# A change to a kernel

A Trainium2 kernel in raw Bass. Each change is traced through the code before it is run; then its result is given, and at the end why.

## The inputs

From the reference program:

~~~python
D_MODEL = 1024
BATCH = 1
SEQ = 256
DEPTH = 2
HEAD_DIM = 64
ROPE_DIM = HEAD_DIM // 4
ROPE_THETA = 500000.0
NORM_EPS = 1e-6
Q_BLOCK = 128
D_FF = 4 * D_MODEL
A_HEADS = 8
A_NOPE = HEAD_DIM - ROPE_DIM
A_KV_RANK = 256
IDX_HEADS = 8
IDX_DIM = 64
TOPK_MAX = 256
B_HEADS = 8
C_HEADS = 16
C_KV_GROUPS = 2
C_HPG = C_HEADS // C_KV_GROUPS
CMP_LEN = 32
CMP_STRIDE = 16
CMP_HIDDEN = 2 * HEAD_DIM
SEL_LEN = 64
SEL_N_MAX = 16
WINDOW = 512
N_BRANCH = 3
FORCE_SCORE = 1e4
AB_WIDTHS = (A_HEADS * HEAD_DIM, A_KV_RANK, ROPE_DIM, IDX_HEADS * IDX_DIM, IDX_DIM, IDX_HEADS,
             B_HEADS * HEAD_DIM, B_HEADS * HEAD_DIM, B_HEADS * HEAD_DIM, B_HEADS)
AB_IN = sum(AB_WIDTHS)
C_WIDTHS = (C_HEADS * HEAD_DIM,) + (C_KV_GROUPS * HEAD_DIM,) * 6 + (C_HEADS * N_BRANCH,)
C_IN = sum(C_WIDTHS)
MIX_WIDTH_AB = (A_HEADS + B_HEADS) * HEAD_DIM
MIX_WIDTH_C = C_HEADS * HEAD_DIM
N_EVEN = (DEPTH + 1) // 2
N_ODD = DEPTH // 2
DEPTH_2 = 1
N_MIXERS = 2
EXPAND = 2
EPS = 1e-6
def setup_inputs(seed=0):
    out = dict(first_inputs(seed))
    for name, value in second_inputs(seed + 1).items():
        if name != "x":
            out[name + "_2"] = value
    return out
def setup_inputs(seed=0):
    import zlib
    import numpy as np
    out = dict(_drawn_inputs(seed))
    spreads = {}
    factors = {'a_kv_norm': 8.0,
     'a_kidx_norm': 3.246,
     'c_b_gate': 4.165,
     'c_pe_k': 21.963,
     'c_pe_v': 8.0,
     'l0_norm_g_2': 3.899,
     'l0_q_norm_g_2': 8.0,
     'l0_k_norm_g_2': 8.0,
     'l0_lam_q1_2': 8.0,
     'l0_lam_k1_2': 8.0,
     'l0_lam_q2_2': 32.544,
     'l0_lam_k2_2': 26.04,
     'l0_head_norm_g_2': 23.799}
    for name, (base, spread) in spreads.items():
        noise = np.random.default_rng([zlib.crc32(name.encode()), seed]).standard_normal(out[name].shape)
        drawn = base * np.exp(spread * noise) if base else spread * noise
        out[name] = __import__('jax').numpy.asarray(drawn.astype(out[name].dtype))
    for name, factor in factors.items():
        out[name] = (out[name] * factor).astype(out[name].dtype)
    return out
~~~

## The kernel

This version passes the check below. Parts that the changes do not touch are left out, as marked.

~~~python
from contextlib import ExitStack
import numpy as np
import concourse.bass as bass
from concourse import mybir
F32 = mybir.dt.float32
F32R = mybir.dt.float32r
ALU = mybir.AluOpType
ACT = mybir.ActivationFunctionType
AX = mybir.AxisListType
P = 128
SEQ = 256
T = SEQ // P
D = 1024
KD = D // P
DFF = 4096
HD = 64
ROPE = 16
HALF = ROPE // 2
SCALE = HD ** -0.5
# ... lines 20 to 29 left out
C_HEADS = 16
CG = 2
HPG = C_HEADS // CG
# ... lines 33 to 36 left out
N_CMP = (SEQ - CMP_LEN) // CMP_STRIDE + 1
NJ = CMP_LEN // 2
# ... lines 39 to 49 left out
GW = 512
# ... lines 51 to 61 left out
U_CQ = U_C + 4
U_CMP = U_CQ + 4
# ... lines 64 to 90 left out
C_BM = C_CM + T * N_CMP
C_SLOPE = C_BM + HPG
C_HALF = C_SLOPE + L_HEADS
# ... lines 94 to 104 stand in the diff
    c = np.zeros((P, C_ALL), np.float32)
    q = np.arange(P)
    c[:, C_ID:C_ID + P] = np.eye(P)
# ... lines 108 to 112 left out
    for t, k0, nk in ((0, 0, P), (1, P, SEQ)):
# ... lines 114 to 119 left out
        seen = ends[None, :] <= tok[:, None]
# ... lines 121 to 134 left out
        self.eng, self.sem, self.n = eng, sem, 0
# ... lines 136 to 143 left out
    i, before = step
    return at(before * per + n, i, per)
def program(nc, x, stream, consts_d, cols_d, rows_d, sel_d, out):
    with ExitStack() as ctx:
        def sb(name, shape, dt=F32):
            return ctx.enter_context(nc.sbuf_tensor(name, shape, dt))
        def sem(name):
            return ctx.enter_context(nc.semaphore(name))
# ... lines 152 to 156 left out
        xh, xl = xhl[:, :, 0, :], xhl[:, :, 1, :]
        Y = sb("Y", [P, T, AB_IN])
        QK = sb("QK", [P, 21, SEQ])
# ... lines 160 to 163 left out
        col = sb("col", [P, COL_ALL])
# ... lines 165 to 183 left out
        st = sb("st", [P, 160])
# ... lines 185 to 195 left out
        acc = [ctx.enter_context(nc.psum_tensor(f"acc{i}", [P, 512], F32)) for i in range(4)]
        pair = [ctx.enter_context(nc.psum_tensor(f"pair{i}", [P, 512], F32)) for i in range(2)]
        ptp = ctx.enter_context(nc.psum_tensor("ptp", [P, 512], F32))
        misc = ctx.enter_context(nc.psum_tensor("misc", [P, 512], F32))
# ... lines 200 to 202 left out
        w_hi, w_lo, w_used = sem("w_hi"), sem("w_lo"), sem("w_used")
# ... lines 204 to 210 left out
        z_turned, z_act, z_dve = sem("z_turned"), sem("z_act"), sem("z_dve")
# ... lines 212 to 214 left out
        roped = sem("roped")
        a_stat, a_rstd = sem("a_stat"), sem("a_rstd")
# ... lines 217 to 223 stand in the diff
        s_scored, s_peaked, s_exped = sem("s_scored"), sem("s_peaked"), sem("s_exped")
        s_turned, s_copied, s_mixed = sem("s_turned"), sem("s_copied"), sem("s_mixed")
# ... lines 226 to 249 left out
        TK = ((0, 0, P), (1, P, SEQ))
# ... lines 251 to 268 left out
        def pe_group(pe, g, u0, n, w, k0=0, block_b=None, free=None, after=None, ready=None, close=True):
            for uu in range(n):
# ... lines 271 to 289 left out
                last.then_inc(w_used, 1)
                if after is not None:
                    after(uu)
        def pe_turn_block(pe, b, src, ccs=range(4)):
# ... lines 294 to 303 left out
        def pe_turn_z(pe, z, blocks, bank=None):
            bank = pair[z % 2] if bank is None else bank
            for c, tiles in enumerate(blocks):
                for t in range(T):
                    last = nc.tensor.transpose(bank[:, c * SEQ + t * P:c * SEQ + (t + 1) * P],
                                               tiles[t], ident)
            last.then_inc(z_turned, 1)
        def pe_scores(m, qi, ki, half, keys=None, moff=0):
            b = slice(64 * half, 64 * half + 64)
            for t, k0, nk in TK:
                last = nc.tensor.matmul(pair[m % 2][:, k0:k0 + nk], QK[b, qi, t * P:(t + 1) * P],
                                        QK[b, ki, 0:nk], start=True, stop=keys is None,
                                        skip_group_check=True)
# ... lines 317 to 333 left out
        def act_split(act, u, i=None):
            act.wait_ge(landed[u % RAW], at(16 * (u // RAW + 1), i, 16 * UPS // RAW))
            if u >= SPLIT:
                act.wait_ge(w_used, at(u - SPLIT + 1, i, UPS))
            nc.scalar.activation(wh[:, u % SPLIT, :], raw[:, u % RAW, :], ACT.Copy).then_inc(w_hi, 1)
        def dve_split(dve, u, i=None):
            dve.wait_ge(w_hi, at(u + 1, i, UPS))
            nc.vector.tensor_tensor(wl[:, u % SPLIT, :], raw[:, u % RAW, :],
                                    wh[:, u % SPLIT, :].bitcast(F32), ALU.subtract).then_inc(w_lo, 1)
        def act_turn_block(act, b, gain=None, ccs=range(4), k0=0):
            for cc in ccs:
# ... lines 345 to 347 left out
                src = pair[q % 2][:, :].rearrange("p (c s) -> p c s", c=2)
                if gain is None:
                    last = nc.scalar.activation(dst, src, ACT.Copy)
                else:
                    for c in range(2):
                        last = nc.scalar.activation(dst[:, c, :], src[:, c, :], ACT.Copy,
                                                    scale=col[:, gain + 2 * cc + c:gain + 2 * cc + c + 1])
                last.then_inc(hi_out, 1)
        def dve_turn_block(dve, b, gain=None, ccs=range(4), k0=0):
            for cc in ccs:
# ... lines 358 to 361 left out
                src = pair[q % 2][:, :].rearrange("p (c s) -> p c s", c=2)
# ... lines 363 to 380 left out
        def evac(eng, g, u_end, t, dst, scale, w, i=None, view=None):
            eng.wait_ge(w_used, at(u_end, i, UPS))
            src = acc[2 * (g % 2) + t][:, 0:w]
            if view is not None:
                src = view(src)
            if t == 0:
                nc.scalar.activation(dst, src, ACT.Copy, scale=scale[:, 0:1]).then_inc(ev_act, 1)
            else:
                nc.vector.tensor_scalar(dst, src, scale[:, 1:2], None, ALU.mult).then_inc(ev_dve, 1)
# ... lines 390 to 408 left out
        def head_pairs(c0, n=2):
# ... lines 410 to 415 left out
        AB_Z = ((pair[0], head_pairs(AQI)), (pair[1], head_pairs(AQI + 2 * P)),
                (ptp, [[kid[:, t, a, :] for t in range(T)] for a in range(2)]),
                (pair[0], head_pairs(AQ)), (pair[1], head_pairs(AQ + 2 * P)),
                (ptp, ka_pairs(0)), (misc, ka_pairs(2)),
                (pair[0], head_pairs(BQ)), (pair[1], head_pairs(BQ + 2 * P)),
                (ptp, head_pairs(BK)), (misc, head_pairs(BK + 2 * P)))
# ... lines 422 to 428 stand in the diff
        NZ_C = (len(c_blocks) + 1) // 2
        Z_L = Z_C + NZ_C
        def z_out(z, n, dst, scale=None, bank=None):
            bank = pair[z % 2] if bank is None else bank
            d, s = dst.rearrange("p c s -> p (c s)"), bank[:, 0:n * SEQ]
            if z % 2 == 0:
                ins = nc.scalar.activation(d, s, ACT.Copy, scale=1.0 if scale is None else scale)
            elif scale is None:
                ins = nc.vector.tensor_copy(d, s)
            else:
                ins = nc.vector.tensor_scalar(d, s, scale, None, ALU.mult)
            ins.then_inc((z_act, z_dve)[z % 2], 1)
        def z_free(eng, z):
            if z >= 2:
                eng.wait_ge((z_act, z_dve)[z % 2], z // 2)
# ... lines 444 to 457 left out
        kct = sml[:, 310:310 + CG * N_CMP]
        gx, gy = hr[0:CG * N_CMP, 0, :], hr[0:CG * N_CMP, 1, :]
        gk = sml[:, 450:480]
        gvr = hq[:, 0, 0:HPG * N_CMP]
# ... lines 462 to 485 left out
        def o_block(s, hd):
            return KD + 4 * (s % 2) + hd
        def o_bank(s, hd):
            return ptp[:, 0:SEQ] if s < FAST else (misc[:, SEQ:], pair[0][:, 0:SEQ], pair[1][:, 0:SEQ], pair[0][:, 0:SEQ])[hd]
        def o_turn_at(s):
            return (10, 12, 13, 15)
        block = ctx.enter_context(nc.Block())
# ... lines 493 to 500 stand in the diff
        def c_pt(st, a):
            return (pt, pt2)[st % 2][:, a, :]
# ... lines 503 to 509 left out
        def _(sp):
# ... lines 511 to 533 left out
        def _(pe):
            mm = nc.tensor.matmul
            def blocks(z0, blks, js, ready):
                for j in js:
                    ready(j)
                    z_free(pe, z0 + j)
                    pe_turn_z(pe, z0 + j, blks[2 * j:2 * j + 2])
# ... lines 541 to 543 left out
            def output_and_turn(g, u0, b, h0, behind):
                pe_group(pe, g, u0, 4, GW, block_b=b, after=behind)
                def turn(uu):
# ... lines 547 to 553 left out
            def mlp(f0, u0, b, h0, next_b, next_h0):
                def up(f, u, i=None, blocks_k=range(KD)):
# ... lines 556 to 569 left out
                    if blocks_k[-1] == KD - 1:
                        last.then_inc(w_used, 1)
# ... lines 572 to 581 left out
                def down(f, u, i=None):
                    down_ready(f, u, i)
                    down_part(f, u, 0)
                    down_part(f, u, 1).then_inc(w_used, 1)
# ... lines 586 to 589 left out
                for k in range(4):
                    mm(acc[k][:, :], zero[0:1, 0:P], zero[0:1, :], start=True, stop=False,
                       skip_group_check=True)
# ... lines 593 to 603 left out
                down_part(FT - 2, u, 1).then_inc(w_used, 1)
                down_part(FT - 1, u + 1, 1, (0,))
                turn_h(next_b, next_h0, 0)
                down_part(FT - 1, u + 1, 1, (1,)).then_inc(w_used, 1)
# ... lines 608 to 632 left out
            def forget_sums():
# ... lines 634 to 638 left out
                mm(misc[0:8, 384:512], lsg[:, 1, :], tri, start=False, stop=True,
                   skip_group_check=True).then_inc(pe_prep, 1)
# ... lines 641 to 650 left out
            def scores(st, q, keys, bias):
                if st >= 2:
                    pe.wait_ge(s_exped, 2 * (st - 1))
                banks = [c_bank(st, t).rearrange("p (a k) -> p a k", a=2) for t in range(T)]
                for t in range(T):
                    mm(banks[t], q[:, t * P:(t + 1) * P], keys[:, :, 0:(t + 1) * P],
                       start=True, stop=False, skip_group_check=True)
                for t in range(T):
                    bias(banks[t], t).then_inc(s_scored, 1)
            def causal(bank, t):
                return mm(bank[:, :, t * P:(t + 1) * P], idr[:, :], mskr[:, :, :], start=False, stop=True,
                          skip_group_check=True)
# ... lines 663 to 676 left out
            def ab_scores(st):
                if st < FOX:
                    def bias(bank, t):
                        n = (t + 1) * P
                        for a in range(2):
                            mm(bank[:, a, :], selr[:, 2 * st + a, :], decay[:, 0:n], start=False, stop=False,
                               skip_group_check=True)
                        return causal(bank, t)
                    scores(st, QK[:, B_QB + st, :], fox_keys(2 * st, 2), bias)
                else:
                    def bias(bank, t):
                        k0, n = TK[t][1:]
# ... lines 689 to 713 left out
            def between(u):
# ... lines 715 to 726 left out
                if u == U_KV + 1:
                    pe.wait_ge(z_act, 2)
                    pe.wait_ge(z_dve, 1)
# ... lines 730 to 747 left out
                if u == U_KB + 3:
                    pe.wait_ge(ev_act, left(G_KB))
                    pe.wait_ge(ev_dve, left(G_KB))
                    pe.wait_ge(z_act, 3)
                    pe.wait_ge(z_dve, 2)
# ... lines 753 to 761 left out
                if u == U_VB + 2:
# ... lines 763 to 765 left out
                    pe.wait_ge(z_act, 4)
                    pe.wait_ge(z_dve, 3)
# ... lines 768 to 783 left out
            def ab_output(uu):
# ... lines 785 to 787 left out
                if uu == 1:
                    pe.wait_ge(s_scaled, STEPS_AB)
# ... lines 790 to 792 left out
            def turn_compress(uu):
                if uu == 1:
                    pe.wait_ge(kv_doubled, 4)
                    for bank, v in ((ptp, kcd), (misc, vcd)):
                        for g in range(CG):
# ... lines 798 to 801 left out
                    last.then_inc(pe_prep, 1)
            pe_group(pe, G_C, U_C, 4, CQ, block_b=3, after=lambda uu: turn_rest(3, H_AB, uu))
# ... lines 804 to 810 stand in the diff
                u = U_CMP + k
                pe.wait_ge(w_lo, u + 1)
                for j in range(8):
                    ws = slice(j * P, (j + 1) * P)
                    c0 = (kv * NJ + uu * 8 + j) * CG * N_CMP
                    cs = slice(c0, c0 + CG * N_CMP)
                    last = mm3(misc[0:CG * N_CMP, kv * P:(kv + 1) * P], xw_h[:, cs], xw_l[:, cs],
                               wh[:, u % SPLIT, ws], wl[:, u % SPLIT, ws],
                               uu == 0 and j == 0, uu == 1 and j == 7)
                last.then_inc(w_used, 1)
                if k >= 2:
                    query_blocks(k - 2)
            def compressed(uu):
                n = CG * N_CMP
                if uu == 1:
                    pe.wait_ge(dve_prep, 8)
                    for kv in range(2):
                        last = nc.tensor.transpose(misc[:, 256 + kv * n:256 + (kv + 1) * n],
                                                   gy[:, kv * P:(kv + 1) * P], ident[0:n, 0:n])
                    last.then_inc(pe_prep, 1)
                if uu == 2:
# ... lines 832 to 845 stand in the diff
                if 0 <= it - 2 < STEPS_C:
# ... lines 847 to 854 stand in the diff
                if 0 <= it - 2 < STEPS_C:
                    turn_p(STEPS_AB + it - 2, 1)
                if 3 <= it < STEPS_C:
                    mix(STEPS_AB + it - 3, c_values(it - 3))
                if it == 3:
                    pe.wait_ge(q_roped, 6)
                    for j in (3, 4):
                        pe_turn_z(pe, Z_C + j, c_blocks[2 * j:2 * j + 2], acc[j - 1])
# ... lines 863 to 875 stand in the diff
                    pe.wait_ge(dve_prep, 11)
                    for k in range(4):
                        last = nc.tensor.transpose(acc[3][0:HPG * N_CMP, k * P:(k + 1) * P],
                                                   pc[:, k * HPG * N_CMP:(k + 1) * HPG * N_CMP], ident)
                    last.then_inc(pe_prep, 1)
                for at_it, t, half in ((10, 0, 1), (10, 1, 1), (12, 0, 0), (13, 1, 0)):
                    if it == at_it:
# ... lines 883 to 887 left out
                        mm(acc[2 + t][:, :], pct[:, k * P:(k + 1) * P], vcb[:, :],
                           start=True, stop=True, skip_group_check=True).then_inc(pe_prep, 1)
# ... lines 890 to 901 stand in the diff
            pe_group(pe, G_C + 3, U_CQ2, 4, GW, after=first_steps)
            for it in range(2, STEPS_C + 2):
                c_iter(it)
                if it == STEPS_C:
                    pe.wait_ge(dve_prep, 14)
                if it >= STEPS_C:
# ... lines 908 to 910 left out
            def c_output(uu):
# ... lines 912 to 915 left out
                if uu == 1:
                    pe.wait_ge(c_added, STEPS_C)
# ... lines 918 to 928 left out
            def l_scores(s, hd):
                if hd == 0:
                    pe.wait_ge(z_act, z_count(s, 2))
                    pe.wait_ge(z_dve, z_count(s, 3))
# ... lines 933 to 940 left out
            def l_mix(s, hd):
# ... lines 942 to 947 left out
                pe_pv(misc, pt[:, hd % 2, :], lambda c: Y[:, c, v0:v0 + VDIM], VDIM).then_inc(l_pv_done, 1)
# ... lines 949 to 960 left out
            def l_turn_heads(s, j0):
# ... lines 962 to 964 left out
                else:
                    pe.wait_ge(z_act, z_count(s, 0))
                    pe.wait_ge(z_dve, z_count(s, 1))
                for j in (j0, j0 + 1):
                    src = (j // 2) * GW + (j % 2) * 2 * P
# ... lines 970 to 1053 left out
        def _(act):
            s_ = nc.scalar
# ... lines 1056 to 1068 left out
            def exponentials(st):
# ... lines 1070 to 1073 left out
                for t in range(T):
                    act.wait_ge(s_peaked, 2 * st + t + 1)
                    for a in range(2):
                        n = (t + 1) * P
                        c0 = t * 2 * P + a * n
# ... lines 1079 to 1121 left out
            for cc in range(4):
# ... lines 1123 to 1126 left out
                for c in range(2):
                    k = 2 * cc + c
                    last = s_.activation(xh[:, k, :], opening[cc][:, c * SEQ:(c + 1) * SEQ], ACT.Copy,
                                         scale=col[:, G_ATTN0 + k:G_ATTN0 + k + 1])
# ... lines 1131 to 1139 left out
            def turned_out(z, dst, scale=1.0):
                act.wait_ge(z_turned, z + 1)
                s_.activation(dst.rearrange("p c s -> p (c s)"), AB_Z[z][0][:, :], ACT.Copy,
                              scale=scale).then_inc(z_act, 1)
            def even_keys(z, dst):
                act.wait_ge(z_turned, z + 1)
                s_.activation(dst, AB_Z[z][0][:, :].rearrange("p (c s) -> p c s", c=2), ACT.Copy,
                              scale=cst[:, C_HALF:C_HALF + 1]).then_inc(pad_act, 1)
            for u in range(U_ABO):
# ... lines 1149 to 1163 left out
                if u == U_QI + 1:
                    act.wait_ge(dve_prep, 1)
                    s_.activation(fe, fe, ACT.Exp, scale=-1.0).then_inc(act_c, 1)
                    act.wait_ge(act_c, 1)
                    s_.activation(fe, fe, ACT.Ln, bias=1.0).then_inc(act_prep, 1)
                if u == U_QI + 2:
                    act.wait_ge(c_turned, 1)
                    for c in range(2):
                        last = s_.activation(xh[:, KD + c, :], ptp[:, c * SEQ:(c + 1) * SEQ], ACT.Copy,
                                             scale=col[:, G_KVN + c:G_KVN + c + 1])
# ... lines 1174 to 1213 left out
            act.sem_inc(z_act, 2)
# ... lines 1215 to 1222 left out
            s_.activation(sml[:, 300:302], sml[:, 300:302], ACT.Exp).then_inc(lam_done, 1)
# ... lines 1224 to 1229 left out
            s_.activation(gate, gate, ACT.Tanh, scale=0.5).then_inc(act_prep, 1)
            split(U_CQ + 1 + LEAD)
            split(U_CQ + 2 + LEAD)
            act.wait_ge(dve_mid, 1)
# ... lines 1234 to 1243 stand in the diff
            for uu in range(1, 4):
                split(U_CK + uu + LEAD)
# ... lines 1246 to 1254 stand in the diff
                if 0 <= it - 2 < STEPS_C:
                    p_first(STEPS_AB + it - 2)
                if it - 1 < STEPS_C:
                    exponentials(STEPS_AB + it - 1)
                if it >= STEPS_C:
                    act_turn_block(act, 4, ccs=(it - STEPS_C,))
# ... lines 1261 to 1268 stand in the diff
                if it == 11:
# ... lines 1270 to 1275 stand in the diff
            act_sumsq(act, N_F, apart=True)
            for u in range(2):
# ... lines 1278 to 1299 left out
            def l_output_high(s, hd):
                act.wait_ge(l_o_turned, HPS * s + hd + 1)
                s_.activation(xh[:, o_block(s, hd), :], o_bank(s, hd), ACT.Copy, scale=gain_col).then_inc(l_o_hi, 1)
# ... lines 1303 to 1319 left out
            def project(s, u):
# ... lines 1321 to 1327 left out
                if u in (4, 8):
# ... lines 1329 to 1331 left out
                    s_.activation(spare(j), Y[:, :, j * GW:(j + 1) * GW], ACT.Square).then_inc(l_squared, 1)
                if u == (16 if s > 0 else 15):
                    act.wait_ge(ev_act, E0 + 4 * s + 4)
                    act.wait_ge(ev_dve, E0 + 4 * s + 4)
                    s_.activation(spare(2), Y[:, :, 3 * GW:4 * GW], ACT.Tanh, scale=0.5).then_inc(l_z_tanh, 1)
                for k, v in enumerate(z_turn_at(s)):
                    if u == v + 1:
                        j = 2 * k
                        act.wait_ge(z_turned, Z_L + 4 * s + j + 1)
# ... lines 1341 to 1363 left out
        def _(pool):
# ... lines 1365 to 1390 left out
            for t in range(T):
                g.tensor_copy(ka[:, t, :, 0:ROPE], Y[:, t, AKR:AKR + ROPE].unsqueeze(1)
                              .broadcast_to([P, 8, ROPE])).then_inc(roped, 1)
            pool.wait_ge(a_stat, 1)
            pc_.link(pool_rsqrt(rr(S_CKV), ss(S_CKV), KV_RANK, pc_.link))
            pool_rsqrt(rr(S_KI), ss(S_KI), HD, pc_.link).then_inc(a_rstd, 1)
# ... lines 1397 to 1403 left out
            def coefficients(st):
                pool.wait_ge(s_exped, 2 * st + 2)
                return g.tensor_tensor(c_stat(rs, st), c_stat(su, st),
                                       mone[:, 0:1].unsqueeze(2).broadcast_to([P, 2, T]), ALU.pow)
            for it in range(STEPS_AB):
# ... lines 1409 to 1416 stand in the diff
                    pool.wait_ge(ev_act, left(G_C + 1))
                    pool.wait_ge(ev_dve, left(G_C + 1))
                else:
                    pool.wait_ge(k_roped, 2)
                for t in range(T):
                    v = Y[:, t, c0:c0 + P].rearrange("p (g d) -> p g d", g=CG)
                    g.tensor_copy(dst[:, t].rearrange("p (g a) d -> p g a d", g=CG),
                                  v.unsqueeze(2).broadcast_to([P, CG, 2, HD])).then_inc(kv_doubled, 1)
            pool.wait_ge(dve_prep, 6)
            for it in range(STEPS_C + 3):
# ... lines 1427 to 1430 left out
                if it < STEPS_C:
                    s_ = STEPS_AB + it
# ... lines 1433 to 1436 left out
                if st >= 0:
                    pool.wait_ge(s_scaled, STEPS_AB + st + 1)
# ... lines 1439 to 1469 left out
            def table(s, hd):
# ... lines 1471 to 1474 left out
                g.tensor_tensor(tab(hd), dist, cst[:, c:c + 1].broadcast_to([P, KEYS]), ALU.mult).then_inc(l_table, 1)
# ... lines 1476 to 1503 left out
        def _(dve):
# ... lines 1505 to 1512 left out
            def residual_group(g, u0, n, half, i=None, ahead=True, scale=None):
# ... lines 1514 to 1516 left out
                dve.wait_ge(w_used, at(u0 + n, i, UPS))
                for t in range(T):
                    hs = h[:, t, half * 512:(half + 1) * 512]
                    if scale is None:
                        v_.tensor_tensor(hs, acc[2 * (g % 2) + t][:, :], hs, ALU.add).then_inc(h_done, 1)
# ... lines 1522 to 1524 left out
            def peaks(st):
                for t in range(T):
                    dve.wait_ge(s_scored, 2 * st + t + 1)
# ... lines 1528 to 1611 left out
            def idx_sums(y):
                dve.wait_ge(idx_relu, y + 1)
                for a in range(2):
# ... lines 1615 to 1617 left out
                    for t, k0, nk in TK:
                        c0 = t * 2 * P + a * nk
# ... lines 1620 to 1630 left out
            def turned_out(z, dst, scale=None):
# ... lines 1632 to 1635 left out
                else:
                    v_.tensor_scalar(d, AB_Z[z][0][:, :], scale, None, ALU.mult).then_inc(z_dve, 1)
            def odd_keys(z, dst):
                dve.wait_ge(z_turned, z + 1)
# ... lines 1640 to 1642 left out
            for u in range(U_ABO):
# ... lines 1644 to 1655 left out
                if u == U_QI + 2:
                    dve.wait_ge(act_prep, 1)
                    v_.scalar_tensor_tensor(out=lsg, in0=fl, scalar=0.0, in1=fe, op0=ALU.min,
                                            op1=ALU.subtract).then_inc(dve_prep, 1)
# ... lines 1660 to 1669 left out
                if u == U_QA + 1:
# ... lines 1671 to 1675 left out
                    v_.tensor_copy(kid[:, :, 1, HD:P], kid[:, :, 0, 0:HD]).then_inc(dve_prep, 1)
                if u == U_QA + 2:
                    dve.wait_ge(pe_prep, 1)
                    ch.link(v_.tensor_scalar(decay[0:B_HEADS, :], misc[0:B_HEADS, 256:512], -1.0, None, ALU.mult))
                    v_.scalar_tensor_tensor(out=decay[LOW:LOW + B_HEADS, :], in0=misc[0:B_HEADS, 256:512], scalar=-1.0,
                                            in1=decay[0:B_HEADS, :].bitcast(F32), op0=ALU.mult,
                                            op1=ALU.subtract).then_inc(decay_set, 1)
                    dve.wait_ge(decay_set, 1)
                    dve.sem_inc(dve_prep, 1)
                    v_.tensor_copy(idr[:, :], ident).then_inc(masks_set, 1)
                    v_.tensor_copy(mskr[:, :, :], caus[:, 0:P].unsqueeze(1).broadcast_to([P, 2, P])).then_inc(masks_set, 1)
# ... lines 1687 to 1734 left out
            dve.sem_inc(z_dve, 2)
# ... lines 1736 to 1742 left out
                dve_turn_block(dve, 3, G_ATTN1, (2 + uu,))
                split(U_C + uu + LEAD)
            dve.wait_ge(lam_done, 2)
# ... lines 1746 to 1751 stand in the diff
            dve.wait_ge(rstd_done, 3)
            evac(dve, G_C, U_C + 4, 1, Y[:, 1, 0:CQ], rr(N_A1), CQ)
# ... lines 1754 to 1764 left out
            for kv, bank in enumerate((ptp, misc)):
                for g in range(CG):
                    for a in range(2):
# ... lines 1768 to 1771 left out
                        c0 = kv * NJ * CG * N_CMP
# ... lines 1773 to 1780 left out
            v_.tensor_tensor(xw_l[:, :], xw[:, :], xw_h[:, :].bitcast(F32), ALU.subtract).then_inc(dve_prep, 1)
# ... lines 1782 to 1784 left out
            split(U_CMP + LEAD)
            dve.wait_ge(dve_prep, 7)
            dve.wait_ge(ev_act, left(G_C + 2))
            dve.wait_ge(ev_dve, left(G_C + 2))
# ... lines 1789 to 1796 stand in the diff
            ch.link(v_.tensor_scalar(gy, gy, 0.044715, 1.0, ALU.mult, ALU.add))
            v_.tensor_tensor(gy, gy, gx, ALU.mult).then_inc(dve_mid, 1)
# ... lines 1799 to 1805 left out
            v_.tensor_scalar(gk, misc[:, 256:256 + n], 0.5, None, ALU.mult)
            v_.tensor_scalar(gvr.rearrange("p (i c) -> p i c", c=n),
                             misc[:, 256 + n:256 + 2 * n].unsqueeze(1).broadcast_to([P, HPG // CG, n]), 0.5,
                             None, ALU.mult).then_inc(dve_prep, 1)
            split(U_CK + 2 + LEAD)
# ... lines 1811 to 1822 stand in the diff
            dve.wait_ge(ev_act, left(G_C + 3))
# ... lines 1824 to 1833 stand in the diff
            pct_t = [pc[:, t * NH * N_CMP:(t + 1) * NH * N_CMP].rearrange("p (h n) -> p h n", n=N_CMP)
                     for t in range(T)]
            pcall = pc[:, :].rearrange("p (h n) -> p h n", n=N_CMP)
            cm3 = cmx.rearrange("p (t h) -> p t h", t=T)
            over_keys = cmx.unsqueeze(2).broadcast_to([P, T * NH, N_CMP])
# ... lines 1839 to 1842 left out
            for it in range(STEPS_C + 2):
# ... lines 1844 to 1847 left out
                if 0 < it - 2 < STEPS_C:
                    p_second(STEPS_AB + it - 2)
                if it >= 3:
                    c_scaled(it - 3)
                if it >= STEPS_C:
                    dve_turn_block(dve, 4, ccs=(it - STEPS_C,))
# ... lines 1854 to 1861 stand in the diff
                                               .rearrange("p (h n) -> p h n", n=N_CMP),
                                               cst[:, C_CB + t * N_CMP:C_CB + (t + 1) * N_CMP].unsqueeze(1)
                                               .broadcast_to([P, NH, N_CMP]), ALU.add)
# ... lines 1865 to 1867 left out
                    v_.tensor_tensor(pcall, pcall, over_keys, ALU.subtract).then_inc(dve_mid, 1)
# ... lines 1869 to 1875 left out
                if it == 9:
                    dve.wait_ge(pe_prep, 6)
                    v_.tensor_copy(pct[:, :], acc[3][0:HPG * N_CMP, :]).then_inc(dve_prep, 1)
                if it in (12, 13):
                    t = it - 12
                    dve.wait_ge(pe_prep, 9 + t)
                    dve.wait_ge(c_added, 8)
# ... lines 1883 to 1888 stand in the diff
            for t in range(T):
                dve.wait_ge(sq_done, 5 + t)
# ... lines 1891 to 1945 left out
            def l_output_low(s, hd):
                dve.wait_ge(l_o_hi, HPS * s + hd + 1)
                k = o_block(s, hd)
                v_.scalar_tensor_tensor(out=xl[:, k, :], in0=o_bank(s, hd), scalar=gain_col,
                                        in1=xh[:, k, :].bitcast(F32), op0=ALU.mult, op1=ALU.subtract).then_inc(l_o_lo, 1)
# ... lines 1951 to 1979 left out
            def project(s, u):
# ... lines 1981 to 1992 left out
                for k, v in enumerate(z_turn_at(s)):
                    if u == v + 1:
                        j = 2 * k + 1
                        dve.wait_ge(z_turned, Z_L + 4 * s + j + 1)
# ... lines 1997 to 2001 left out
                if 0 < s < FAST and u in (17, 19):
                    if s == 1:
                        dve.wait_ge(h_done, H_F)
                    residual_group((u - 17) // 2, l_unit(s) + u - 1, 2, (u - 17) // 2, ahead=False,
                                   scale=rr(N_F) if s == 1 else None)
# ... lines 2007 to 2029 left out
            for half in range(2):
                if half == 0:
                    dve.wait_ge(l_half, HPS)
                else:
                    dve.wait_ge(w_used, UNITS)
                for t in range(T):
                    hs = h[:, t, half * 512:(half + 1) * 512]
                    v_.tensor_tensor(hs, acc[2 * half + t][:, :], hs, ALU.add).then_inc(h_done, 1)
# ... lines 2038 to 2075 left out
def kernel(**inputs):
# ... lines 2077 to 2082 left out
    assert stream.shape[0] == UNITS
    def chunks(v):
        return v.reshape(-1, P).T
# ... lines 2086 to 2092 stand in the diff
    rows = np.concatenate([a["ab_b_forget"][0], a["a_kidx_norm"][0], a["c_b_gate"][0].reshape(CG, HPG, 3).transpose(2, 1, 0).reshape(-1), a["l0_lam_q1_2"],
                           a["l0_lam_k1_2"], a["l0_lam_q2_2"], a["l0_lam_k2_2"], a["final_norm"]])
    rows = np.ascontiguousarray(np.broadcast_to(rows[None, :], (P, rows.shape[0])))
    arrays = {"x": np.ascontiguousarray(a["x"].reshape(T, P, D)), "stream": stream, "consts": constants(),
              "cols": cols, "rows": rows, "sel": selectors()}
# ... lines 2098 to 2103 left out
~~~

## The check

Each version is built for the chip and then run in the instruction-level simulator with its race detector on. The run must end, and the outputs must be finite and agree with the reference within bounds. A version can fail by a data race, a semaphore race, a deadlock, NaN or inf, wrong values, a read of memory that it has not written, or a refusal by the build. The simulator fills memory that was never written with NaN and refuses most reads of bytes that still belong to an earlier tile.

## Change 1, to the kernel above

~~~diff
--- before.py
+++ after.py
@@ -94,11 +94,11 @@
 C_ALL = C_HALF + 2
 LOW = 32
 G_ATTN0, G_MLP0, G_ATTN1, G_MLP1, G_L0, G_KVN = 0, 8, 16, 24, 32, 40
-PE_K, PE_V, W2K, W2V = 42, 58, 74, 138
-GQ, GK = 202, 203
-G_FIN = 204
-G_HN = 212
-COL_ALL = 213
+PE_K, PE_V, W2K, W2V = 42, 58, 74, 202
+GQ, GK = 266, 267
+G_FIN = 268
+G_HN = 276
+COL_ALL = 277
 R_W = (8, 64, 48, 64, 64, 64, 64, 1024)
 (R_BF, R_KI, R_BG, R_Q1, R_K1, R_Q2, R_K2, R_FIN, R_ALL) = np.cumsum((0,) + R_W).tolist()
 def constants():
@@ -217,7 +217,7 @@
         c_turned, c_hi, c_lo = sem("c_turned"), sem("c_hi"), sem("c_lo")
         dve_prep, act_prep, pe_prep = sem("dve_prep"), sem("act_prep"), sem("pe_prep")
         kv_doubled = sem("kv_doubled")
-        pad_zeroed, k_padded = sem("pad_zeroed"), sem("k_padded")
+        q_hi, q_lo = sem("q_hi"), sem("q_lo")
         sel_set, decay_set, picked_set = sem("sel_set"), sem("decay_set"), sem("picked_set")
         pad_act, pad_dve = sem("pad_act"), sem("pad_dve")
         masks_set, k_roped, o_seeded = sem("masks_set"), sem("k_roped"), sem("o_seeded")
@@ -422,7 +422,6 @@
         NZ_AB = len(AB_Z)
         kcd = ka[:, :, 0:4, :]
         vcd = ka[:, :, 4:8, :]
-        B_Q, B_PAD = 0, 8
         c_blocks = ([tiles_of(Y, CQ + P * i) for i in range(4)] + [tiles_of(Y, CKS), tiles_of(Y, CKW)]
                     + [tiles_of(Y, CQ + P * i) for i in range(4, HPG)])
         Z_C = NZ_AB
@@ -493,8 +492,18 @@
         STEPS_AB = A_HEADS // 2 + B_HEADS // 2
         FOX = B_HEADS // 2
         STEPS_C = C_HEADS
-        def c_keys(g):
-            return QK[:, B_PAD + 2 * g:B_PAD + 2 * g + 2, :]
+        def c_q(st, n=1):
+            tile, at_ = ((xh, KD + 4), (xl, KD + 4), (xh, 0), (xh, 4))[st // 4]
+            return tile[:, at_ + st % 4:at_ + st % 4 + n, :]
+        def c_keys(g, part):
+            return (xh, xl)[part][:, KD + 2 * g:KD + 2 * g + 2, :]
+        def own(g):
+            return slice(64 * g, 64 * g + 64), slice(64 - 64 * g, 128 - 64 * g)
+        def c_q_half(z, g, rows):
+            return c_q(4 * z, 4)[rows, g::2, :]
+        def c_q_bank(z):
+            return (pair[Z_C % 2], pair[(Z_C + 1) % 2], acc[2], acc[3])[z]
+        KC_AT, VC_AT = 320, 352
         FLOOR = -1e20
         def c_bank(st, t):
             return (pair, acc)[t][st % 2][:, 0:2 * (t + 1) * P]
@@ -804,7 +813,7 @@
             pe_group(pe, G_C + 1, U_CQ, 4, GW, after=turn_compress)
             def query_blocks(j):
                 pe.wait_ge(q_roped, 4)
-                blocks(Z_C, c_blocks, (j,), lambda j: None)
+                pe_turn_z(pe, Z_C + j, c_blocks[2 * j:2 * j + 2], c_q_bank(j))
             pe.wait_ge(dve_prep, 7)
             for k in range(4):
                 kv, uu = divmod(k, 2)
@@ -832,14 +841,23 @@
                     pe.wait_ge(dve_prep, 9)
                     for g in range(CG):
                         gs = slice(g * N_CMP, (g + 1) * N_CMP)
-                        mm(misc[64 * g:64 * g + 64, 320:320 + N_CMP], col[:, W2K:W2K + HD], gk[:, gs],
+                        k0 = KC_AT + N_CMP * g
+                        mm(misc[:, k0:k0 + N_CMP], col[:, W2K:W2K + 2 * HD], gk[:, gs],
                            start=True, stop=True, skip_group_check=True)
-                    mm(misc[0:HPG * N_CMP, 336:336 + HD], gvr, col[:, W2V:W2V + HD],
+                    mm(misc[0:HPG * N_CMP, VC_AT:VC_AT + HD], gvr, col[:, W2V:W2V + HD],
                        start=True, stop=True, skip_group_check=True).then_inc(pe_prep, 1)
             pe_group(pe, G_C + 2, U_CK, 4, GW, after=compressed)
             def c_scores(n):
-                i, g = divmod(n, CG)
-                scores(STEPS_AB + n, QK[:, B_Q + i, :], c_keys(g), causal)
+                st = STEPS_AB + n
+                if st >= 2:
+                    pe.wait_ge(s_exped, 2 * (st - 1))
+                banks = [c_bank(st, t).rearrange("p (a k) -> p a k", a=2) for t in range(T)]
+                for t in range(T):
+                    for part in range(2):
+                        mm(banks[t], c_q(n)[:, 0, t * P:(t + 1) * P], c_keys(n % CG, part)[:, :, 0:(t + 1) * P],
+                           start=part == 0, stop=False, skip_group_check=True)
+                for t in range(T):
+                    causal(banks[t], t).then_inc(s_scored, 1)
             def c_values(n):
                 return lambda a: lambda s: Y[:, s, (CVS, CVW)[a] + HD * (n % CG):(CVS, CVW)[a] + HD * (n % CG + 1)]
             def c_iter(it):
@@ -847,8 +865,7 @@
                     turn_p(STEPS_AB + it - 2, 0)
                 if it < STEPS_C:
                     if it == 8:
-                        pe.wait_ge(z_act, 8)
-                        pe.wait_ge(z_dve, 8)
+                        pe.wait_ge(q_lo, 12)
                     c_scores(it)
                 if it >= STEPS_C:
                     mix(STEPS_AB + it - 3, c_values(it - 3))
@@ -863,13 +880,13 @@
                 if it in (5, 6):
                     t = it - 5
                     if t == 0:
-                        pe.wait_ge(z_act, 8)
-                        pe.wait_ge(z_dve, 8)
+                        pe.wait_ge(q_lo, 12)
                         pe.wait_ge(dve_prep, 10)
-                    for i in range(HPG):
-                        c0 = (t * HPG + i) * CG * N_CMP
-                        last = mm(acc[2][:, c0:c0 + CG * N_CMP], QK[:, B_Q + i, t * P:(t + 1) * P],
-                                  kct[:, :], start=True, stop=True, skip_group_check=True)
+                    for n in range(STEPS_C):
+                        c0 = (t * STEPS_C + n) * N_CMP
+                        k0 = (n % CG) * N_CMP
+                        last = mm(acc[2][:, c0:c0 + N_CMP], c_q(n)[:, 0, t * P:(t + 1) * P].bitcast(F32),
+                                  kct[:, k0:k0 + N_CMP], start=True, stop=True, skip_group_check=True)
                     if t == 1:
                         last.then_inc(pe_prep, 1)
                 if it == 9:
@@ -890,12 +907,12 @@
             def first_steps(uu):
                 if uu == 0:
                     pe.wait_ge(k_roped, 4)
-                    blocks(Z_C, c_blocks, (2,), lambda j: None)
+                    pe.wait_ge(q_lo, 2)
+                    pe_turn_z(pe, Z_C + 2, c_blocks[4:6], c_q_bank(0))
                 if uu == 2:
                     pe.wait_ge(masks_set, 2)
-                    pe.wait_ge(z_act, 7)
-                    pe.wait_ge(z_dve, 7)
-                    pe.wait_ge(k_padded, 1)
+                    pe.wait_ge(q_hi, 8)
+                    pe.wait_ge(q_lo, 8)
                     c_iter(0)
                 if uu == 3:
                     c_iter(1)
@@ -1234,10 +1251,17 @@
             s_.activation(xw_h[:, :], xw[:, :], ACT.Copy).then_inc(act_prep, 1)
             split(U_CQ + 3 + LEAD)
             evac(act, G_C + 1, U_CQ + 4, 0, Y[:, 0, CQ:CQ + GW], rr(N_A1), GW)
+            def q_high(z, turn):
+                act.wait_ge(z_turned, turn + 1)
+                for g in range(CG):
+                    rows, _ = own(g)
+                    src = c_q_bank(z)[rows, :].rearrange("p (c s) -> p c s", c=2)
+                    s_.activation(c_q_half(z, g, rows), src, ACT.Copy, scale=SCALE).then_inc(q_hi, 1)
             for uu in range(4):
                 split(U_CMP + uu + LEAD)
-            act.wait_ge(z_turned, Z_C + 2)
-            z_out(Z_C + 1, 2, QK[:, 2:4, :], SCALE)
+                if uu == 2:
+                    q_high(0, Z_C)
+            q_high(1, Z_C + 1)
             split(U_CK + LEAD)
             act.wait_ge(dve_mid, 2)
             s_.activation(gy, gy, ACT.Tanh, scale=0.7978845608028654).then_inc(act_prep, 1)
@@ -1246,9 +1270,11 @@
             evac(act, G_C + 2, U_CK + 4, 0, Y[:, 0, CKS:CKS + GW], rr(N_A1), GW)
             split(U_CQ2 + LEAD)
             act.wait_ge(z_turned, Z_C + 3)
-            act.wait_ge(pad_zeroed, 1)
-            s_.activation(c_keys(0)[0:64, :, :].rearrange("p c s -> p (c s)"), pair[Z_C % 2][0:64, :],
-                          ACT.Copy).then_inc(k_padded, 1)
+            act.wait_ge(w_used, U_CMP + 4)
+            for g in range(CG):
+                src = c_q_bank(0)[own(g)[0], :].rearrange("p (c s) -> p c s", c=2)
+                for rows in own(g):
+                    s_.activation(c_keys(g, 0)[rows, :, :], src, ACT.Copy).then_inc(q_hi, 1)
             for uu in range(1, 4):
                 split(U_CQ2 + uu + LEAD)
             for it in range(1, STEPS_C + 2):
@@ -1261,8 +1287,8 @@
                 if it == 1:
                     evac(act, G_C + 3, U_CQ2 + 4, 0, Y[:, 0, CQ + GW:CQ + 2 * GW], rr(N_A1), GW)
                 if it == 4:
-                    act.wait_ge(z_turned, Z_C + 4)
-                    z_out(Z_C + 3, 2, QK[:, 4:6, :], SCALE, acc[2])
+                    q_high(2, Z_C + 3)
+                    q_high(3, Z_C + 4)
                 if it == 8:
                     act.wait_ge(dve_mid, 3)
                     s_.activation(pc[:, :], pc[:, :], ACT.Exp).then_inc(act_prep, 1)
@@ -1270,6 +1296,7 @@
                     for t in range(T):
                         act.wait_ge(pe_prep, 7 + t)
                         s_.activation(o_tok[:, t, 512:1024], acc[2 + t][:, :], ACT.Copy).then_inc(o_seeded, 1)
+            act.sem_inc(z_act, 2)
             output_and_turn(U_CO, 5, G_MLP1)
             mlp(FT, U_M1, N_M1, 6, G_L0)
             act.wait_ge(h_done, H_M1)
@@ -1409,8 +1436,6 @@
                 coefficients(it).then_inc(s_coef, 1)
             mlp_rstd(N_M0, 2)
             residual_rstd(N_A1, 3)
-            g.memset(QK[:, B_PAD:B_PAD + 4, :], 0.0).then_inc(pad_zeroed, 1)
-            g.memset(kct, 0.0)
             g.memset(o_tok[:, :, 0:512], 0.0).then_inc(pool_const, 1)
             for c0, dst in ((CVC, vcd), (CKC, kcd)):
                 if c0 == CVC:
@@ -1746,6 +1771,15 @@
             ch.link(v_.tensor_tensor(sml[:, 302:303], sml[:, 301:302], sml[:, 300:301], ALU.subtract))
             ch.link(v_.tensor_scalar(neg_lam, sml[:, 302:303], -LAM_0, None, ALU.add))
             ch.link(v_.tensor_scalar(gain_col, gain_col, 0.5 * (1.0 - LAM_0) * VDIM ** 0.5, None, ALU.mult))
+            def q_low(z, turn, seen):
+                dve.wait_ge(z_turned, turn + 1)
+                for g in range(CG):
+                    rows, other = own(g)
+                    dve.wait_ge(q_hi, seen + g + 1)
+                    src = c_q_bank(z)[rows, :].rearrange("p (c s) -> p c s", c=2)
+                    v_.scalar_tensor_tensor(out=c_q_half(z, g, other), in0=src, scalar=SCALE,
+                                            in1=c_q_half(z, g, rows).bitcast(F32), op0=ALU.mult,
+                                            op1=ALU.subtract).then_inc(q_lo, 1)
             tmp = vaf[:, 512:1024]
             for uu in range(2, 4):
                 split(U_C + uu + LEAD)
@@ -1789,8 +1823,7 @@
             rope(v_, ch, heads_of(Y[:, :, CQ:CQ + GW], 8), 8, tmp, q_roped)
             for uu in range(1, 4):
                 split(U_CMP + uu + LEAD)
-            dve.wait_ge(z_turned, Z_C + 1)
-            z_out(Z_C, 2, QK[:, 0:2, :], SCALE)
+            q_low(0, Z_C, 0)
             dve.wait_ge(w_used, U_CMP + 4)
             ch.link(v_.tensor_copy(gx, misc[0:CG * N_CMP, 0:2 * P]))
             ch.link(v_.tensor_tensor(gy, gx, gx, ALU.mult))
@@ -1811,12 +1844,10 @@
             split(U_CK + 3 + LEAD)
             dve.wait_ge(pool_const, 2)
             dve.wait_ge(pe_prep, 4)
-            for g in range(CG):
-                gb = slice(64 * g, 64 * g + 64)
-                v_.tensor_copy(kct[gb, g * N_CMP:(g + 1) * N_CMP], misc[gb, 320:320 + N_CMP])
+            v_.tensor_copy(kct, misc[:, KC_AT:KC_AT + CG * N_CMP])
             n = HPG * N_CMP
             v_.tensor_tensor(vcb.rearrange("p (i d) -> p i d", i=HPG),
-                             misc[0:n, 336:336 + HD].unsqueeze(1).broadcast_to([n, HPG, HD]),
+                             misc[0:n, VC_AT:VC_AT + HD].unsqueeze(1).broadcast_to([n, HPG, HD]),
                              cst[0:n, C_BM:C_BM + HPG].unsqueeze(2).broadcast_to([n, HPG, HD]),
                              ALU.mult).then_inc(dve_prep, 1)
             evac(dve, G_C + 2, U_CK + 4, 1, Y[:, 1, CKS:CKS + GW], rr(N_A1), GW)
@@ -1824,10 +1855,15 @@
             dve.wait_ge(ev_dve, left(G_C + 3))
             rope(v_, ch, heads_of(Y[:, :, CKS:CKS + 2 * P], 4), 4, tmp, k_roped)
             split(U_CQ2 + LEAD)
+            q_low(1, Z_C + 1, 2)
             dve.wait_ge(z_turned, Z_C + 3)
-            dve.wait_ge(pad_zeroed, 1)
-            v_.tensor_copy(c_keys(1)[64:128, :, :].rearrange("p c s -> p (c s)"),
-                           pair[Z_C % 2][64:128, :]).then_inc(z_dve, 1)
+            for g in range(CG):
+                natural = own(g)[0]
+                dve.wait_ge(q_hi, 4 + 2 * g + 1)
+                src = c_q_bank(0)[natural, :].rearrange("p (c s) -> p c s", c=2)
+                for rows in own(g):
+                    v_.tensor_tensor(c_keys(g, 1)[rows, :, :], src, c_keys(g, 0)[natural, :, :].bitcast(F32),
+                                     ALU.subtract).then_inc(q_lo, 1)
             for uu in range(1, 4):
                 split(U_CQ2 + uu + LEAD)
             NH = C_HEADS
@@ -1854,8 +1890,8 @@
                 if it == 1:
                     evac(dve, G_C + 3, U_CQ2 + 4, 1, Y[:, 1, CQ + GW:CQ + 2 * GW], rr(N_A1), GW)
                 if it == 4:
-                    dve.wait_ge(z_turned, Z_C + 5)
-                    z_out(Z_C + 4, 2, QK[:, 6:8, :], SCALE, acc[3])
+                    q_low(2, Z_C + 3, 8)
+                    q_low(3, Z_C + 4, 10)
                 if it == 7:
                     dve.wait_ge(pe_prep, 5)
                     ch.link(*[v_.tensor_tensor(pct_t[t], acc[2][:, t * NH * N_CMP:(t + 1) * NH * N_CMP]
@@ -1883,6 +1919,7 @@
                     v_.tensor_tensor(o_tok[:, t, 0:512], acc[2 + t][:, :], o_tok[:, t, 0:512],
                                      ALU.add).then_inc(dve_prep, 1)
             dve.wait_ge(dve_prep, 14)
+            dve.sem_inc(z_dve, 3)
             output_and_turn(G_CO, U_CO, 5, G_MLP1, lambda: c_scaled(STEPS_C - 1))
             mlp(FT, U_M1, 6, G_L0)
             dve.wait_ge(fin_squared, 1)
@@ -2086,7 +2123,7 @@
     cols = [chunks(a["attn_norm"][0]), chunks(a["mlp_norm"][0]), chunks(a["attn_norm"][1]),
             chunks(a["mlp_norm"][1]), chunks(a["l0_norm_g_2"]), chunks(a["a_kv_norm"][0]),
             chunks(a["c_pe_k"][0].reshape(-1)), chunks(a["c_pe_v"][0].reshape(-1)),
-            a["c_cmp_k_w2"][0], a["c_cmp_v_w2"][0],
+            a["c_cmp_k_w2"][0], a["c_cmp_k_w2"][0], a["c_cmp_v_w2"][0],
             np.tile(a["l0_q_norm_g_2"], 2)[:, None], np.tile(a["l0_k_norm_g_2"], 2)[:, None],
             chunks(a["final_norm"]), a["l0_head_norm_g_2"][:, None]]
     cols = np.ascontiguousarray(np.concatenate(cols, axis=1))
~~~

### Trace

1. Hunks in order.
- Column constants: W2K becomes 128 wide, W2V 202, GQ/GK 266/267, G_FIN 268, G_HN 276, COL_ALL 277.
- Semaphores: `pad_zeroed`, `k_padded` give way to `q_hi`, `q_lo`.
- `B_Q`, `B_PAD` go. `c_q`, `c_keys`, `own`, `c_q_half`, `c_q_bank`, `KC_AT`, `VC_AT` come.
- PE: `query_blocks` loses `z_free`; compressed matmuls move in `misc`; `c_scores` does two parts per bank; compressed scores go per head; waits become `q_hi`/`q_lo`.
- ACT: `q_high` for z = 0..3, key highs with `w_used`, late `sem_inc(z_act, 2)`.
- Pool: two memsets removed.
- DVE: `q_low`, key lows, full `kct` copy, late `sem_inc(z_dve, 3)`.
- Host: `c_cmp_k_w2` appears twice in `cols`.

2. Columns. 74 + 64 + 64 = 202, + 64 = 266, then 267, 268, + 8 = 276, + 1 = 277. The host list gives the same order and widths. `col` grows by 256 bytes per partition; the total cannot be formed from the printed lines.

3. Compressed keys. `col[:, W2K:W2K + 2 * HD]` gives M = 128 with the key repeated in both halves. g = 0 writes misc 320..334 and g = 1 writes 335..349; values write 352..415. The transposes occupy 256..315, so nothing overlaps. Each is a single matmul with `start=True`, so clearing bank bits harms no open sum. `kct` is 30 columns on all partitions, fully written by one copy; its memset is not needed, and `pool_const` keeps its increment on the `o_tok` memset.

4. Query layout. For n = 0: xh block KD+4; n = 5: xl block KD+5; n = 15: xh block 7. `c_q_half(z, g, rows)` takes blocks g and g+2 of four, which are heads n = 4z+g and 4z+g+2. Bank z has c = 0, 1 for the two column blocks, with group g on partitions 64g..64g+63. Step n uses group n % 2, so the mapping agrees. Own rows hold the high part and the other rows the low part. Keys are repeated in both halves, so part 0 yields (hi + lo)·k_hi and part 1 adds (hi + lo)·k_lo. That is the product wanted.

5. Compressed score columns: c0 = (t·16 + n)·15, last 31·15 = 465, end 480 < 512. The old address (t·8 + i)·30 + 15g is the same. The `.bitcast(F32)` makes both operands four-byte fp32.

6. Counts. `q_hi`: z0 gives 2, z1 gives 4, the keys 8, z2 10, z3 12. `q_lo` runs the same way. `q_low(0, Z_C, 0)` waits 1, 2; `q_low(1, .., 2)` waits 3, 4; `q_low(2, .., 8)` waits 9, 10; the last waits 11, 12. PE waits `q_lo` 2, then 8, then 12. All are reachable.

7. Does the early `q_high(0, Z_C)` in the ACT loop deadlock? It stands after `split(U_CMP + 2 + LEAD)`. PE issues the transposes after unit U_CMP+2, which needs `w_lo` U_CMP+3. ACT and DVE can both have produced that before ACT blocks; DVE's further split waits only for ACT afterwards. `q_roped` 4 comes from DVE's rope, earlier than those splits. No cycle. At it == 4 DVE waits for ACT, whose `exponentials` needs peaks of step 3 only, already given.

8. Are the pair banks free without `z_free`? Their preceding use is the turning of block 3. The G_C projection reads those high and low blocks, so a bank read must precede it; PE's exact waits are in left-out lines. Key transposes reuse pair[1] after `q_lo` 2, and that DVE read itself waited `q_hi` 2, so both readers are done. `c_iter(0)` writes pair[0] after `q_lo` 8, covering z1.

9. xh blocks 0..7 hold the input of G_C+3. `q_high(2, Z_C + 3)` waits z_turned Z_C+4, signalled by transposes at it == 3 behind that group's matmuls. The Trainium skill's TensorE page has matmuls complete in program order, so the reads are over. `act_turn_block` on block 4 starts at it = 16, after the last scores. Blocks KD..KD+3 are guarded by `act.wait_ge(w_used, U_CMP + 4)`; where `xw_h` lies is not printed.

10. z counters. With Z_C = 11, z_act stands at 6 and z_dve at 5 after AB. Adding 2 and 3 gives 8 and 8, matching the old end values and Z_L = 16.

11. Operands of `q_low`: one PSUM input and one SBUF input on the same rows, with output shifted by 64 partitions. The `decay[LOW:...]` line shifts partitions likewise. No pair of SBUF inputs in different quadrants arises.

12. Do ACT and DVE read one PSUM bank together? For queries, DVE at g = 0 waits `q_hi` seen+1, then reads rows 0..63, while ACT may be reading rows 64..127 for g = 1. These are different quadrants, which the skill's PSUM page lets run together.

13. The keys differ. ACT for g = 0 issues two copies, `for rows in own(g)`, and both read `c_q_bank(0)[own(g)[0], :]`, that is pair[1] rows 0..63. They raise `q_hi` to 5 and 6. DVE has `dve.wait_ge(q_hi, 4 + 2 * g + 1)`, so at g = 0 it starts on 5. It then reads `src`, pair[1] rows 0..63, while ACT's second copy reads the same bank and quadrants. Nothing orders these two. At g = 1 DVE waits 7 and ACT's eighth copy reads rows 64..127 beside it. The bytes written are disjoint or complete, since in1 is only the natural half; the clash lies in the bank reads alone.

14. Is read against read a fault? The skill's PSUM page says any two engines on one bank × quadrant at once collide, ScalarE read with VectorE read included, and readers get wrong data. The printed hi/lo pairs elsewhere wait for the whole ACT read: `l_output_low` waits `l_o_hi` before using the same bank. Whether `odd_keys` orders itself is in left-out lines.

15. Weighing. Arithmetic, layout, counts and progress all close. The unordered item is the key split on pair[1], where DVE is released after the first of two ACT reads of the same quadrants. ACT's second copy begins right behind the first, so overlap is likely if DVE is already waiting. The forecast is a PSUM bank conflict there; the main doubt is whether the checker counts two reads, and otherwise the version should pass.

Verdict before the run: it fails with a data race (chance of passing: 42 in 100).

### Result

The version failed with a data race.

~~~text
PsumBankConflict: PSUM bank conflict (core 0): DVE READ(pair1) and the earlier Activation READ(pair1) both use PSUM bank 5, partitions 0-31, and nothing orders them: the earlier instruction is Activation instruction #304 and engine DVE is only synchronized with Activation instructions through #303.
Prior Instruction I-5064 : ACT Activation out=[dt.float32r@xhl_set+528384:[[8192, 64], [512, 2], [1, 256]]] in=[dt.float32@pair1_set:[[512, 64], [1, 512]], 0, 1, 0] func=ActivationFunctionType.Copy  update:S[q_hi]++1
Current Instruction I-7182 : DVE TensorTensor wait:S[q_hi]>=5 out=[dt.float32r@xhl_set+4352:[[8192, 64], [512, 2], [1, 256]]] in=[dt.float32@pair1_set:[[512, 64], [1, 512]], dt.float32@xhl_set+4096:[[8192, 64], [512, 2], [1, 256]]] op=AluOpType.subtract  update:S[q_lo]++1
~~~

## Trying a fix

Step 13 found this fault. The earlier read, ACT's I-5064, is the second copy of g = 0, which raises `q_hi` to 6; DVE's I-7182 waits only `S[q_hi]>=5`. One repair is to make DVE wait for both copies of each group: 6, then 8.

~~~diff
--- before.py
+++ after.py
@@ -1860,5 +1860,5 @@
             for g in range(CG):
                 natural = own(g)[0]
-                dve.wait_ge(q_hi, 4 + 2 * g + 1)
+                dve.wait_ge(q_hi, 4 + 2 * g + 2)
                 src = c_q_bank(0)[natural, :].rearrange("p (c s) -> p c s", c=2)
                 for rows in own(g):
~~~

The waits become 6 and 8, so both ACT copies from a group's quadrants of pair[1] end before DVE reads them. ACT issues all four copies without waiting on DVE between them, so no deadlock arises. `q_low` keeps its counts, since ACT reads each query group only once. What remains is a fault hidden so far: a block of xh or xl still in use, or the late z counters, where left-out lines decide. Chance of passing: 77 in 100.

The patched version passed the check.

The run confirms that waiting for both copies of each group ends the conflict in the simulator; the patched version was not run on a chip. It cures the fault: DVE's subtractions now start after ACT's last read of those quadrants. It gives up only the overlap of the second copy with them, and the split keys stay intact. The printed query splits need no such mend, with one ACT read per group.

## Why change 1 failed

The deciding rule is that two engines may not use one bank × quadrant unordered, even when both only read. The message states it, and the PSUM page of the Trainium skill agrees. Before the change ACT read partitions 0..63 of the key bank and DVE read 64..127, once each, so different quadrants protected them.

A chip would be harmed when the reads overlap: that page measured the collision error and wrong data. This kernel was not run on one.

The trace in hindsight. The forecast was right, and step 13 decided it. The result settles the doubt of step 15, whether two reads count as a conflict: they do. The patched version, differing only in that wait, also bears out the closures of counts, layout and progress for the simulator. Steps 8, 9 and 14 left points open on left-out lines: PE's waits before reusing the pair banks, the place of `xw_h`, and `odd_keys`. The trace named no second fault, and the passing run showed none.

To carry over. When one engine makes several reads of a PSUM bank and increments a semaphore after each, check that another engine reading the same bank × quadrant is ordered against every one of them: it waits for the last, or the reads that it does not wait for are themselves ordered after its own. A wait for the one that produced its operand is not enough by itself.
